# A change to a kernel

A Trainium2 kernel in raw Bass. Each change is traced through the code before it is run; then its result is given, and at the end why.

## The inputs

From the reference program:

~~~python
D_MODEL = 1024
BATCH = 1
SEQ = 512
DEPTH = 2
N_MIXERS = 2
CHUNK = 128
GMLP_WIDTH = D_MODEL
GMLP_GROUPS = 8
GMLP_GROUP_DIM = GMLP_WIDTH // GMLP_GROUPS
RWKV_HEAD = 64
RWKV_HEADS = D_MODEL // RWKV_HEAD
DECAY_LORA = 64
AAA_LORA = 64
MV_LORA = 32
GATE_LORA = 160
D_FF = 4 * D_MODEL
N_A = (DEPTH + 1) // 2
N_B = DEPTH // 2
N_VRES = max(N_B - 1, 0)
ALPHA = (2.0 * DEPTH) ** 0.25
BETA = (8.0 * DEPTH) ** -0.25
LN_EPS = 1e-5
GN_EPS = 64e-5
kernel_name = 'hybrid_gmlp_rwkv7_deepnorm_trunk'
~~~

The reference program's inputs, by name, type and shape:

~~~text
x: float32 [1, 512, 1024]
ln1_g: float32 [2, 1024]
ln1_b: float32 [2, 1024]
ln2_g: float32 [2, 1024]
ln2_b: float32 [2, 1024]
ffn_w1: float32 [2, 1024, 4096]
ffn_w2: float32 [2, 4096, 1024]
gm_w_in: float32 [1, 1024, 2048]
gm_vn_g: float32 [1, 1024]
gm_vn_b: float32 [1, 1024]
gm_ws: float32 [1, 8, 128, 128]
gm_bs: float32 [1, 8, 128]
gm_w_out: float32 [1, 1024, 1024]
rw_mu: float32 [1, 6, 1024]
rw_w_rkv: float32 [1, 3, 1024, 1024]
rw_w0: float32 [1, 1024]
rw_w1: float32 [1, 1024, 64]
rw_w2: float32 [1, 64, 1024]
rw_a0: float32 [1, 1024]
rw_a1: float32 [1, 1024, 64]
rw_a2: float32 [1, 64, 1024]
rw_g1: float32 [1, 1024, 160]
rw_g2: float32 [1, 160, 1024]
rw_k_k: float32 [1, 1024]
rw_k_a: float32 [1, 1024]
rw_r_k: float32 [1, 16, 64]
rw_gn_g: float32 [1, 1024]
rw_gn_b: float32 [1, 1024]
rw_w_o: float32 [1, 1024, 1024]
rw_v0: float32 [0, 1024]
rw_v1: float32 [0, 1024, 32]
rw_v2: float32 [0, 32, 1024]
~~~

## The kernel

This version passes the check below. Parts that the changes do not touch are left out, as marked.

~~~python
import math
from contextlib import ExitStack
import concourse.bass as bass
from concourse import mybir
P = 128
SLOTS = 4
LN_EPS = 1e-5
GN_EPS = 64e-5
BASE = 8
LEVELS = (8, 16, 32, 64)
ALU = mybir.AluOpType
ACT = mybir.ActivationFunctionType
AX = mybir.AxisListType
F32 = mybir.dt.float32
F32R = mybir.dt.float32r
class Tally:
    def __init__(self, sem):
        self.sem, self.n = sem, 0
    def inc(self, instruction):
        instruction.then_inc(self.sem, 1)
# ... lines 21 to 26 left out
    def nth(self, per_step, k):
        return self.i * (2 * per_step) + (self.c * per_step + k)
    def loaded(self):
        return self.i * 16 + (self.c // 2 + 1) * 16
def trunk(nc, x, ln1_g, ln1_b, ln2_g, ln2_b, ffn_w1, ffn_w2, gm_w_in, gm_vn_g, gm_vn_b, gm_ws, gm_bs,
          gm_w_out, rw_mu, rw_w_rkv, rw_w0, rw_w1, rw_w2, rw_a0, rw_a1, rw_a2, rw_g1, rw_g2, rw_k_k,
          rw_k_a, rw_r_k, rw_gn_g, rw_gn_b, rw_w_o, out):
    _, S, D = x.shape
    depth, _, FF = ffn_w1.shape
    GROUPS = gm_ws.shape[1]
    TT, KT, FT = S // P, D // P, FF // P
    ALPHA = (2.0 * depth) ** 0.25
    HALF = D // 2
    HEADS, N = rw_r_k.shape[1:]
    LORA, GLORA = rw_w1.shape[2], rw_g1.shape[2]
    HH = HEADS // 2
# ... lines 43 to 61 left out
    first_slab, first_act, at, act_at = {}, {}, 0, 0
    for name, kind, count, _ in stream:
        first_slab[name] = at
# ... lines 65 to 68 left out
    with ExitStack() as ctx:
# ... lines 70 to 80 left out
        def sem(name):
            return ctx.enter_context(nc.semaphore(name))
# ... lines 83 to 85 left out
        a_hi = sb("a_hi", [P, SLOTS, S], F32R)
# ... lines 87 to 94 left out
        ident = sb("ident", [P, P])
# ... lines 96 to 107 left out
        def over(name, shape):
            size = 4
            for n in shape[1:]:
                size *= n
            where, cursor[0] = cursor[0], cursor[0] + (size + 31) // 32 * 32
            assert cursor[0] <= cursor[1], name
            return sb(name, shape, at=where)
# ... lines 115 to 140 left out
        early = over("early", [P, 2, 4, HALF])
        late = over("late", [P, 2, 2, HALF])
        SIG, AA, KK, RR = range(4)
        GG, VV = range(2)
        tok_ar = over("tok_ar", [P, 2, HALF])
        tok_bk = over("tok_bk", [P, 2, 2, HALF])
        A_, R_, B_, K_ = range(4)
        turned4 = over("turned4", [P, 2, PAIRS, 4, P])
        kkn, p_mid, p_inv, p_prev, scratch, k_gain = (over(name, [P, HALF]) for name in
# ... lines 150 to 158 stand in the diff
        inv_t = over("inv_t", [P, 2, HH, P])
        inv = over("inv", [P, HH, P])
# ... lines 161 to 168 stand in the diff
        gn = sb("gn", [P, 2, D], at=place["gains"])
        mu = sb("mu", [P, 6, KT])
        mu_rows = sb("mu_rows", [6 * KT, P])
        halves = sb("halves", [P, 2])
        select = sb("select", [P, BASE])
        decays = sb("decays", [P, 2, PAIRS, 2])
        small = sb("small", [P, 9, HH])
        SQ, NORM, RNORM, YSUM, YVAR, YSTD, YR, BONUS = range(8)
        def inverse_of(half):
            growing = inv_t[:, half]
            stages = [("turn", gram[:, half, :, B_A, :], None, gram_t, "act", False)]
            for level in range(len(LEVELS)):
                stages += [("turn", growing, None, inv, "act", True),
                           ("left", level_n[level % 2], growing, left_inv, "act", False),
                           ("add", inv, left_inv, growing, "dve", True)]
# ... lines 184 to 190 left out
        bank = [ctx.enter_context(nc.psum_tensor(f"bank{b}", [P, S], F32)) for b in range(8)]
        raw_in = [sem(f"raw_in{j}") for j in range(SLOTS)]
        w_hi_ready, w_lo_ready, slab_used = sem("w_hi_ready"), sem("w_lo_ready"), sem("slab_used")
        a_hi_ready, a_lo_ready = sem("a_hi_ready"), sem("a_lo_ready")
        tile_summed = sem("tile_summed")
        bank_read = sem("bank_read")
        squared = sem("squared")
        v_read = sem("v_read")
        x_in = [sem(f"x_in{t}") for t in range(TT)]
        gains_in, ws_arrived, bs_arrived = sem("gains_in"), sem("ws_arrived"), sem("bs_arrived")
        ident_ready, ws_masked, wsT_summed, wsT_ready = sem("ident_ready"), sem("ws_masked"), sem("wsT_summed"), sem("wsT_ready")
        x_turned, xT_ready, xT_split = sem("x_turned"), sem("xT_ready"), sem("xT_split")
        var_ready, std_ready, x_ready, v_ready = sem("var_ready"), sem("std_ready"), sem("x_ready"), sem("v_ready")
        mixed, gated = sem("mixed"), sem("gated")
        dve_done, pool_done = sem("dve_done"), sem("pool_done")
        stored = sem("stored")
        lora_in, rw_in, gn_in = sem("lora_in"), sem("rw_in"), sem("gn_in")
        lora_mixed, lora_used, lora_summed, low_ready = sem("lora_mixed"), sem("lora_used"), sem("lora_summed"), sem("low_ready")
        bank_projected, proj_read = sem("bank_projected"), sem("proj_read")
        stage_out = [sem("stage_out0"), sem("stage_out1")]
        x_mixed, ones_ready, masks_ready, state_zero = sem("x_mixed"), sem("ones_ready"), sem("masks_ready"), sem("state_zero")
        early_in, late_in = [sem("early_in0"), sem("early_in1")], [sem("late_in0"), sem("late_in1")]
        late_used = sem("late_used")
        cum_summed, lx_ready, exp_ready = sem("cum_summed"), sem("lx_ready"), sem("exp_ready")
        kk_scaled, kk_squared, ss_ready, norm_ready, k_ready = (
            sem("kk_scaled"), sem("kk_squared"), sem("ss_ready"), sem("norm_ready"), sem("k_ready"))
# ... lines 217 to 222 stand in the diff
            sem("start_ready"), sem("x_summed"), sem("xs_ready"), sem("u_summed"), sem("us_ready"))
        mu_in, mu_turned, mu_ready = sem("mu_in"), sem("mu_turned"), sem("mu_ready")
        y_summed, s_summed, state_ready = sem("y_summed"), sem("s_summed"), sem("state_ready")
        yc_ready, yq_ready, yvar_ready, ystd_ready, yr_ready, bonus_ready, y_done = (
            sem("yc_ready"), sem("yq_ready"), sem("yvar_ready"), sem("ystd_ready"), sem("yr_ready"),
# ... lines 228 to 234 stand in the diff
            with engine.Fori(0, (STEPS - 2) // 2) as i:
                for c in (1, 2):
                    iteration(Step(i, c), Step(i, c - 1), Step(i, c + 1))
            iteration(Step(0, STEPS - 1), Step(0, STEPS - 2), None)
        block = ctx.enter_context(nc.Block())
        @block.sync
        def _(sp):
            def load(name, source, i, j):
                n0 = first_slab[name]
                if n0 + j >= SLOTS or not isinstance(i, int) or i > 0:
                    sp.wait_ge(w_lo_ready, i * SLOTS + (n0 + j - SLOTS + 1))
# ... lines 246 to 248 left out
                sp.dma_start(dst, source(i * SLOTS + j)).then_inc(raw_in[j], 16)
            def load_early(t, half):
                sp.dma_start(early[:, half, :, :],
                             proj[0:4, t, :, half * HALF:(half + 1) * HALF].rearrange("u p n -> p u n")
# ... lines 253 to 257 left out
            for name, _, count, source in stream:
                if count == KT:
                    for i in range(count // SLOTS):
                        for j in range(SLOTS):
                            if (name, i, j) == ("v", 0, 1):
                                for t in range(TT):
                                    sp.dma_start(x_tok[:, t, :], x[0, t * P:(t + 1) * P, :]).then_inc(x_in[t], 16)
                            if (name, i, j) == ("rw_out", 0, 1):
                                for z in range(2):
                                    sp.wait_ge(stage_out[z], 16 * 5 * TT // 2)
                                load_early(0, 0)
                                load_early(0, 1)
                                for z in range(2):
                                    sp.wait_ge(stage_out[z], 16 * 6 * TT // 2)
                                load_late(0, 0)
                                load_late(0, 1)
                                with sp.Fori(1, TT) as t:
                                    for half in range(2):
                                        sp.wait_ge(bonus_ready, t * 2 + (half - 1))
# ... lines 277 to 283 stand in the diff
                            sp.dma_start(mu_rows[:], rw_mu[0].rearrange("m (k p) -> (m k) p", p=P)).then_inc(mu_in, 16)
                            sp.dma_start(bs_all[:], gm_bs.partition_broadcast(P).rearrange("p a g t -> p (a g) t")
                                         ).then_inc(bs_arrived, 16)
                            for half, vector in enumerate((gm_vn_g, gm_vn_b)):
                                sp.dma_start(gains[:, half, :], vector.partition_broadcast(P).rearrange("p a n -> p (a n)")
                                             ).then_inc(gains_in, 16)
                        if (name, i) == ("key", 0):
                            sp.wait_ge(slab_used, first_slab["key"])
                            for row, vector in ((k_k, rw_k_k), (k_a, rw_k_a),
                                                (r_k, rw_r_k.rearrange("a h n -> a (h n)"))):
                                sp.dma_start(row[:], vector.partition_broadcast(P).rearrange("p a n -> p (a n)")
                                             ).then_inc(rw_in, 16)
                            sp.wait_ge(x_ready, 2 * TT)
                            for g, vector in enumerate((rw_gn_g, rw_gn_b)):
                                sp.dma_start(gn[:, g, :], vector.partition_broadcast(P).rearrange("p a n -> p (a n)")
                                             ).then_inc(gn_in, 16)
                else:
                    for j in range(SLOTS):
                        load(name, source, 0, j)
                    if name == "down0":
                        sp.wait_ge(slab_used, first_slab["down0"])
# ... lines 305 to 310 left out
                        for i in range(1, count // SLOTS):
                            for j in range(SLOTS):
                                load(name, source, i, j)
                            for dst, small_source in small_loads[2 * (i - 1):2 * i]:
                                sp.dma_start(dst, small_source).then_inc(lora_in, 16)
# ... lines 316 to 319 left out
            for t in range(TT):
                sp.wait_ge(x_ready, 3 * TT + t + 1)
                sp.dma_start(out[0, t * P:(t + 1) * P, :], x_tok[:, t, :]).then_inc(stored, 16)
            sp.wait_ge(stored, 16 * TT)
        @block.gpsimd
        def _(pool):
            nc.gpsimd.memset(ident[:], 0.0).then_inc(pool_done, 1)
# ... lines 327 to 375 left out
            def level_of(q, level):
                if level == 0:
                    pool.wait_ge(base_linked, q.nth(4 + 2 * (BASE - 1), 4))
# ... lines 379 to 387 left out
            def scale_k(n):
                now, gain = early[:, n.half], k_a[:, n.half * HALF:(n.half + 1) * HALF]
# ... lines 390 to 397 left out
                nc.gpsimd.tensor_tensor(now[:, KK, :], now[:, KK, :], k_gain[:], ALU.add).then_inc(k_ready, 1)
            def bonus_terms(n):
# ... lines 400 to 405 left out
                nc.gpsimd.tensor_tensor(rk[:], rk[:], r_k[:, col], ALU.mult).then_inc(rk_ready, 1)
            def finish(s):
# ... lines 408 to 417 left out
                link(1, nc.gpsimd.tensor_tensor(heads(bonus_v[:]), heads(late[:, half, VV, :]),
                                                per_head(BONUS + half), ALU.mult))
                pool.wait_ge(yr_ready, s.nth(1, 1))
                link(2, nc.gpsimd.tensor_tensor(heads(yc[:]), heads(yc[:]), per_head(YR), ALU.mult))
                link(3, nc.gpsimd.tensor_tensor(yc[:], yc[:], gn[:, 0, col], ALU.mult))
                link(4, nc.gpsimd.tensor_tensor(yc[:], yc[:], gn[:, 1, col], ALU.add))
                link(5, nc.gpsimd.tensor_tensor(yc[:], yc[:], bonus_v[:], ALU.add))
                nc.gpsimd.tensor_tensor(y_tok[:, s.t, col], yc[:], late[:, half, GG, :], ALU.mult
                                        ).then_inc(late_used, 1)
            def iteration(q, s, n):
# ... lines 428 to 431 left out
                level_of(q, 2)
                level_of(q, 3)
                if s:
                    finish(s)
                if n:
# ... lines 437 to 445 stand in the diff
            def load_gains(q, g, b):
                act.wait_ge(x_ready if q > 1 else v_ready, max(q - 1, 1) * TT)
                nc.scalar.dma_start(gains[:, 0, :], g.partition_broadcast(P).rearrange("p a n -> p (a n)")
                                    ).then_inc(gains_in, 16)
                nc.scalar.dma_start(gains[:, 1, :], b.partition_broadcast(P).rearrange("p a n -> p (a n)")
                                    ).then_inc(gains_in, 16)
            def round_weights(i, j, n0):
                n0, j = n0 + j // SLOTS * SLOTS, j % SLOTS
                act.wait_ge(raw_in[j], i * 16 + 16 * (n0 // SLOTS + 1))
                if not isinstance(i, int) or n0 + i * SLOTS >= SLOTS:
                    act.wait_ge(slab_used, i * SLOTS + (n0 + j - SLOTS + 1))
                nc.scalar.activation(w_hi[:, j, :], raw[:, j, :], ACT.Copy).then_inc(w_hi_ready, 1)
            AHEAD = 2
            def ahead(i, j, n0):
                if isinstance(i, int) and n0 + i * SLOTS + j + AHEAD >= SLABS:
                    return
                round_weights(i, j + AHEAD, n0)
            def row_product(name, count, source, wait_source=None, begun=0):
                n0 = first_slab[name]
                def left(i, j):
                    if isinstance(i, int) and i * SLOTS + j < begun:
                        return
                    if wait_source is not None:
                        wait_source(i * SLOTS + j)
                    nc.scalar.activation(a_hi[:, j, :], source(i * SLOTS + j), ACT.Copy).then_inc(a_hi_ready, 1)
                def group(i):
                    for j in range(SLOTS):
                        ahead(i, j, n0)
                        left(i, j)
                group(0)
                if count > 2 * SLOTS:
                    with act.Fori(1, count // SLOTS - 1) as i:
                        group(i)
                i = count // SLOTS - 1
                ahead(i, 0, n0)
                for j in range(SLOTS):
                    left(i, j)
                    if j == SLOTS - 2:
                        ahead(i, 1, n0)
            def next_weights(name, count):
                for j in range(AHEAD, SLOTS):
                    ahead(count // SLOTS - 1, j, first_slab[name])
# ... lines 488 to 515 left out
            nc.scalar.activation(a_hi[:, 0, :], xT[:, 0, PAD:], ACT.Copy).then_inc(a_hi_ready, 1)
            round_weights(0, 1, 0)
            row_product("v", KT, lambda k: xT[:, k, PAD:], begun=1)
            for t in range(TT):
                if t < TT - 1:
                    act.wait_ge(tile_summed, t + 1)
                else:
                    next_weights("v", KT)
                    act.wait_ge(slab_used, first_slab["u"])
# ... lines 525 to 527 left out
            for f in range(KT):
# ... lines 529 to 532 left out
                act.wait_ge(slab_used, n0 + f + 1)
                nc.scalar.activation(uT[:, f, :], bank[f % SLOTS][:], ACT.Gelu).then_inc(bank_read, 1)
                if f == 3:
                    for h in range(2):
                        act.wait_ge(wsT_summed, h + 1)
                        nc.scalar.activation(wsT[:, 4 * h:4 * h + 4, :], bank[6 + h][:].rearrange("p (g t) -> p g t", t=P),
                                             ACT.Copy).then_inc(wsT_ready, 1)
# ... lines 540 to 543 left out
            row_product("gm_out", KT, lambda k: gatedT[:, k, :], lambda k: act.wait_ge(gated, 2 * k + 2))
            finish_norm("gm_out", KT, 1, 1, True)
            def mlp(layer):
                n0 = first_slab[f"up{layer}"]
                def up_body(i, j, further=True):
                    act.wait_ge(slab_used, i * SLOTS + (n0 + j + 1))
# ... lines 550 to 557 left out
                for j in range(SLOTS):
                    up_body(FT // SLOTS - 1, j, j < AHEAD)
                    if j < 2:
                        nc.scalar.activation(a_hi[:, j, :], big[:, j, :], ACT.Copy).then_inc(a_hi_ready, 1)
# ... lines 562 to 568 left out
            nc.scalar.activation(low_a[0:LORA, :], bank[5][0:LORA, :], ACT.Copy).then_inc(low_ready, 1)
            nc.scalar.activation(low_g[:], bank[6][:], ACT.Sigmoid).then_inc(low_ready, 1)
            nc.scalar.activation(low_gb[:], bank[7][0:GLORA - P, :], ACT.Sigmoid).then_inc(low_ready, 1)
            def projected(u, t, function, weights=None):
                z = u * TT + t
                if z >= 2:
                    act.wait_ge(stage_out[z % 2], 16 * (z // 2))
# ... lines 576 to 579 left out
                nc.scalar.dma_start(proj[(SIG, AA, 4 + GG, KK, RR, 4 + VV)[u], t], stage[:, z % 2, :]).then_inc(stage_out[z % 2], 16)
# ... lines 581 to 583 left out
            def norm_of(n):
                act.wait_ge(ss_ready, n.nth(1, 1))
                nc.scalar.activation(small[:, NORM, :], small[:, SQ, :], ACT.Sqrt).then_inc(norm_ready, 1)
            products = ("key", "receptance", "value")
            def left_operand(u, k):
                act.wait_ge(x_mixed, u * KT + k + 1)
                nc.scalar.activation(a_hi[:, k % SLOTS, :], mix[:, k % SLOTS, :], ACT.Copy).then_inc(a_hi_ready, 1)
# ... lines 591 to 596 left out
            for u, name in enumerate(products):
# ... lines 598 to 608 left out
                for t in range(TT):
                    if t < TT - 1:
                        act.wait_ge(tile_summed, row_products.index(name) * (TT - 1) + t + 1)
                    else:
# ... lines 613 to 615 left out
                        act.wait_ge(slab_used, n0 + KT)
# ... lines 617 to 624 left out
            def copy_x(s):
                act.wait_ge(x_summed, s.nth(1, 1))
                nc.scalar.activation(xs[:], bank[4][:], ACT.Copy).then_inc(xs_ready, 1)
            def copy_u(s):
                act.wait_ge(u_summed, s.nth(1, 1))
                nc.scalar.activation(us[:], bank[5][:], ACT.Copy).then_inc(us_ready, 1)
            def square_y(s):
                act.wait_ge(yc_ready, s.nth(1, 1))
                nc.scalar.activation(xs[:], yc[:], ACT.Square).then_inc(yq_ready, 1)
            def std_y(s):
                act.wait_ge(yvar_ready, s.nth(1, 1))
                nc.scalar.activation(small[:, YSTD, :], small[:, YVAR, :], ACT.Sqrt).then_inc(ystd_ready, 1)
            def iteration(q, s, n):
                for p in range(PAIRS):
                    act.wait_ge(turned_summed, q.nth(PAIRS, p + 1))
                    nc.scalar.activation(turned4[:, q.half, p].rearrange("p a t -> p (a t)"), bank[4 + p][:],
                                         ACT.Copy).then_inc(turned_ready, 1)
                for z in range(STAGES):
                    if z in ON_ACT:
                        for g in range(2):
                            act.wait_ge(inv_summed, q.nth(2 * STAGES, 2 * z + g + 1))
                            nc.scalar.activation(inverse[q.half][z][3][:, 4 * g:4 * g + 4, :],
                                                 bank[2 * (z % 2) + g][:].rearrange("p (h t) -> p h t", t=P), ACT.Copy
# ... lines 648 to 658 left out
                        norm_of(n)
                    if s and z == 8:
                        std_y(s)
            decays_of(Step(0, 0))
            for z in range(2):
# ... lines 664 to 689 stand in the diff
            finish_norm("down1", FT, 4, None)
        @block.vector
        def _(dve):
            done = Tally(dve_done)
            def then(instruction):
# ... lines 695 to 699 left out
            def low_of(i, j, m0, source):
                dve.wait_ge(a_hi_ready, i * SLOTS + (m0 + j + 1))
                nc.vector.tensor_tensor(a_lo[:, j, :], source(i * SLOTS + j), a_hi[:, j, :].bitcast(F32),
                                        ALU.subtract).then_inc(a_lo_ready, 1)
            def groups(count, body):
                if count == KT:
                    for i in range(count // SLOTS):
                        for j in range(SLOTS):
                            body(i, j)
                else:
                    with dve.Fori(0, count // SLOTS) as i:
                        for j in range(SLOTS):
                            body(i, j)
            def normalise(y, var_before, result):
# ... lines 714 to 723 left out
                nc.vector.scalar_tensor_tensor(y, y, rstd[:, 0:1], gains[:, 1, :],
                                               ALU.mult, ALU.add).then_inc(result, 1)
            def residual_norm(name, which, times, split=True):
                dve.wait_ge(gains_in, 32 * (which + 2))
                product = [s[0] for s in stream if s[1] == "rows"].index(name)
                for t in range(TT):
                    if t < TT - 1:
                        dve.wait_ge(tile_summed, product * (TT - 1) + t + 1)
                    else:
                        dve.wait_ge(slab_used, first_slab[name] + dict((s[0], s[2]) for s in stream)[name])
# ... lines 734 to 786 left out
            def mlp(layer, up_before):
                def square(i, j):
                    dve.wait_ge(bank_read, i * SLOTS + (up_before + j + 1))
                    nc.vector.tensor_tensor(big[:, i * SLOTS + j, :], relu[:, j % 2, :], relu[:, j % 2, :],
                                            ALU.mult).then_inc(squared, 1)
# ... lines 792 to 823 left out
            for u, (name, which) in enumerate((("key", K_MIX), ("receptance", R_MIX), ("value", V_MIX))):
                m0 = first_act[name]
                def mix_slab(k):
                    if u * KT + k >= SLOTS:
                        dve.wait_ge(a_lo_ready, m0 + k - SLOTS + 1)
# ... lines 829 to 831 left out
                for k in range(KT):
                    low_of(k // SLOTS, k % SLOTS, m0, lambda k: mix[:, k % SLOTS, :])
# ... lines 834 to 837 left out
            def by_head(ap):
                return ap.rearrange("p (h n) -> p h n", n=N)
            def per_head(k):
                return small[:, k, :].unsqueeze(2).broadcast_to([P, HH, N])
            def prep_link(n, k, instruction):
                instruction.then_inc(prep_linked, 1)
# ... lines 844 to 850 stand in the diff
                                        ALU.mult).then_inc(kk_scaled, 1)
            def sum_kk(n):
                dve.wait_ge(kk_squared, n.nth(1, 1))
                nc.vector.tensor_reduce(small[:, SQ, :], by_head(scratch[:]), AX.X, ALU.add).then_inc(ss_ready, 1)
            def decay_before(n):
                dve.wait_ge(cum_summed, n.nth(1, 1))
                nc.vector.scalar_tensor_tensor(p_prev[:], early[:, n.half, SIG, :], -DECAY, bank[4][:],
                                               ALU.mult, ALU.add).then_inc(lx_ready, 1)
            def normalise_kk(n):
                dve.wait_ge(norm_ready, n.nth(1, 1))
                prep_link(n, 1, nc.vector.tensor_scalar(small[:, NORM, :], small[:, NORM, :], 1e-12, None, ALU.max))
                prep_link(n, 2, nc.vector.reciprocal(small[:, RNORM, :], small[:, NORM, :]))
                prep_link(n, 3, nc.vector.tensor_tensor(by_head(kkn[:]), by_head(kkn[:]), per_head(RNORM), ALU.mult))
            def scale_b(n):
                prep_link(n, 4, nc.vector.scalar_tensor_tensor(scratch[:], kkn[:], -1.0, early[:, n.half, AA, :],
                                                               ALU.mult, ALU.mult))
            def decay_ab(n):
                dve.wait_ge(exp_ready, n.nth(4, 2))
                nc.vector.tensor_tensor(tok_ar[:, A_, :], kkn[:], p_prev[:], ALU.mult).then_inc(tok_ready, 1)
                dve.wait_ge(exp_ready, n.nth(4, 3))
                nc.vector.tensor_tensor(tok_bk[:, n.half, 0, :], scratch[:], p_inv[:], ALU.mult).then_inc(tok_ready, 1)
            def decay_kr(n):
                now = early[:, n.half]
                dve.wait_ge(k_ready, n.nth(1, 1))
                dve.wait_ge(exp_ready, n.nth(4, 3))
                nc.vector.tensor_tensor(tok_bk[:, n.half, 1, :], now[:, KK, :], p_inv[:], ALU.mult).then_inc(tok_ready, 1)
                dve.wait_ge(exp_ready, n.nth(4, 4))
                nc.vector.tensor_tensor(tok_ar[:, R_, :], now[:, RR, :], p_mid[:], ALU.mult).then_inc(tok_ready, 1)
            def sum_bonus(n):
                dve.wait_ge(rk_ready, n.nth(1, 1))
                nc.vector.tensor_reduce(small[:, BONUS + n.half, :], by_head(rk[:]), AX.X, ALU.add
                                        ).then_inc(bonus_ready, 1)
            def start_of(s):
                for e in range(2):
                    rows_, cols_ = slice(e * N, (e + 1) * N), slice(e * N, (e + 1) * N)
                    nc.vector.tensor_tensor(start[rows_, :, cols_], state[rows_, s.half, :, cols_],
                                            decays[rows_, s.half, :, 0:1].broadcast_to([N, PAIRS, N]), ALU.mult
                                            ).then_inc(start_ready, 1)
            def state_behind(s):
                dve.wait_ge(s_summed, s.nth(1, 1))
# ... lines 891 to 911 stand in the diff
                dve.wait_ge(ystd_ready, s.nth(1, 1))
                nc.vector.reciprocal(small[:, YR, :], small[:, YSTD, :]).then_inc(yr_ready, 1)
            def four_heads(mask):
                return mask[:].unsqueeze(1).broadcast_to([P, 4, P])
            def iteration(q, s, n):
                if s:
                    start_of(s)
                for h in range(HH):
                    dve.wait_ge(gram_summed, q.nth(HH, h + 1))
                    nc.vector.tensor_tensor(gram[:, q.half, h, :, :].rearrange("p (g a) t -> p g a t", a=2),
                                            bank[4 + h % 4][:].rearrange("p (g a t) -> p g a t", g=2, a=2),
                                            keep_before[:].unsqueeze(1).broadcast_to([P, 2, 2, P]),
                                            ALU.mult).then_inc(gram_ready, 1)
                def link(k, instruction):
                    instruction.then_inc(base_linked, 1)
                    dve.wait_ge(base_linked, q.nth(4 + 2 * (BASE - 1), k))
                for g in range(2):
                    four = slice(4 * g, 4 * g + 4)
                    dve.wait_ge(gram_ready, q.nth(HH, 4 * g + 4))
# ... lines 931 to 949 left out
                for g in range(2):
                    four = slice(4 * g, 4 * g + 4)
                    nc.vector.tensor_tensor(
# ... lines 953 to 955 left out
                        ALU.mult).then_inc(base_ready, 1)
# ... lines 957 to 984 left out
            first_step, last_step = Step(0, 0), Step(0, STEPS - 1)
# ... lines 986 to 992 left out
            dve.wait_ge(slab_used, first_slab["rw_out"])
            then(nc.vector.memset(state[:], 0.0))
            then(nc.vector.memset(start[:], 0.0))
            then(nc.vector.tensor_reduce(select[:], ident[:].rearrange("p (m j) -> p j m", j=BASE), AX.X, ALU.add))
            for c in range(BASE):
                here = select[:, c:c + 1].broadcast_to([P, HH])
                then(nc.vector.tensor_copy(terms[:, :, c, c], here))
                if c == 0:
                    then(nc.vector.tensor_copy(block_inv[:, :, 0], here))
            for z in range(2):
# ... lines 1003 to 1016 stand in the diff
            then(nc.vector.tensor_tensor(yc[:], yc[:], gn[:, 0, col], ALU.mult))
# ... lines 1018 to 1024 stand in the diff
        @block.tensor
        def _(pe):
            def slab_arrived(n):
                pe.wait_ge(w_hi_ready, n + 1)
                pe.wait_ge(w_lo_ready, n + 1)
            def row_tile(j, t, start, stop):
                tok = slice(t * P, (t + 1) * P)
                for a, ws in ((a_hi, (w_hi, w_lo)), (a_lo, (w_hi,))):
                    for w in ws:
                        for h in range(2):
                            last = nc.tensor.matmul(bank[2 * t + h][:], a[:, j, tok], w[:, j, h * HALF:(h + 1) * HALF],
                                                    start=start and a is a_hi and w is w_hi,
# ... lines 1037 to 1043 stand in the diff
                    pe.wait_ge(w_lo_ready, i * SLOTS + (n0 + j + 1))
                    pe.wait_ge(a_hi_ready, i * SLOTS + (m0 + j + 1))
                    pe.wait_ge(a_lo_ready, i * SLOTS + (m0 + j + 1))
                def group(i, start):
                    for j in range(SLOTS):
                        arrived(i, j)
                        for t in first_tiles if start and j == 0 else range(TT):
                            if start and j == 0 and bank_free is not None:
# ... lines 1052 to 1058 stand in the diff
                for t in range(TT):
                    for j in range(SLOTS):
                        if t == 0:
                            arrived(count // SLOTS - 1, j)
                        last = row_tile(j, t, False, j == SLOTS - 1)
                        if t == TT - 1:
                            last.then_inc(slab_used, 1)
                        if turning is not None and t >= 2 and j == 1:
                            turn_x(turning, t - 2)
                    if t < TT - 1:
                        last.then_inc(tile_summed, 1)
                if turning is not None and not split_turns:
                    for t in range(2, TT):
                        turn_x(turning, t)
            def column_slab(i, j, n0, tokens=slice(0, S), used=True):
# ... lines 1074 to 1082 left out
                if used:
                    last.then_inc(slab_used, 1)
# ... lines 1085 to 1109 left out
            for f in range(KT):
# ... lines 1111 to 1115 left out
                if f == 2:
# ... lines 1117 to 1123 left out
                    nc.tensor.transpose(bank[5][:, 0:6 * KT], mu_rows[:], ident[0:6 * KT, 0:6 * KT]).then_inc(mu_turned, 1)
# ... lines 1125 to 1173 left out
            for u, name in enumerate(("key", "receptance", "value")):
                row_product(name, KT, None, lambda t: pe.wait_ge(proj_read, 8 * (u + 2) + 2 * t + 2))
# ... lines 1176 to 1186 left out
            def interactions(q):
# ... lines 1188 to 1195 left out
                for p in range(PAIRS):
                    pe.wait_ge(turned_ready, q.nth(PAIRS, p + 1))
                    for e in range(2):
                        h = 2 * p + e
                        pe.wait_ge(turned_ready, q.nth(PAIRS, h % 4 + 1))
                        if h >= 4:
                            pe.wait_ge(gram_ready, q.nth(HH, h - 3))
# ... lines 1203 to 1232 left out
            def state_change(s):
                pe.wait_ge(us_ready, s.nth(1, 1))
                for p in range(PAIRS):
                    c = slice(p * P, (p + 1) * P)
                    nc.tensor.matmul(bank[6][:, c], tok_bk[:, s.half, 0, c], us[:, c], start=p == 0, stop=False,
                                     skip_group_check=True)
                    last = nc.tensor.matmul(bank[6][:, c], tok_bk[:, s.half, 1, c], late[:, s.half, VV, c],
                                            start=False, stop=True, skip_group_check=True)
                last.then_inc(s_summed, 1)
            def y_product(s):
# ... lines 1243 to 1251 left out
                last.then_inc(y_summed, 1)
            def iteration(q, s, n):
                interactions(q)
                for z, (what, left, right, _, _, next_to_last) in enumerate(inverse[q.half]):
                    for g in range(2):
                        if z == 0:
                            pe.wait_ge(gram_ready, q.nth(HH, 4 * g + 4))
# ... lines 1259 to 1268 left out
                        for h in range(4 * g, 4 * g + 4):
                            dst = bank[2 * (z % 2) + g][:, (h % 4) * P:(h % 4 + 1) * P]
                            if what == "turn":
                                last = nc.tensor.transpose(dst, left[:, h, :], ident[:])
# ... lines 1273 to 1280 left out
                    nc.tensor.matmul(bank[2][:], keep_block[:], spread[:].rearrange("p j h c -> p (j h c)"),
                                     start=True, stop=True).then_inc(replicated, 1)
                    if s:
                        u_product(s)
                        state_change(s)
                    if n:
                        log_decays(n)
                    if s:
                        y_product(s)
            pe.wait_ge(proj_read, 8 * 5 + 6)
            log_decays(Step(0, 0))
# ... lines 1292 to 1315 stand in the diff
        "rw_g2", "rw_k_k", "rw_k_a", "rw_r_k", "rw_gn_g", "rw_gn_b", "rw_w_o"]
def kernel(**inputs):
    import numpy as np
    import concourse.bacc as bacc
    from concourse.bass_utils import run_bass_kernel_spmd
# ... lines 1321 to 1330 left out
~~~

## The check

Each version is built for the chip and then run in the instruction-level simulator with its race detector on. The run must end, and the outputs must be finite and agree with the reference within bounds. A version can fail by a data race, a semaphore race, a deadlock, NaN or inf, wrong values, a read of memory that it has not written, or a refusal by the build. The simulator fills memory that was never written with NaN and refuses most reads of bytes that still belong to an earlier tile.

## Change 1, to the kernel above

~~~diff
--- before.py
+++ after.py
@@ -150,9 +150,9 @@
                                                   ("kkn", "p_mid", "p_inv", "p_prev", "scratch", "k_gain"))
         gram_t = over("gram_t", [P, HH, P])
         in_block = over("in_block", [P, HH, P])
-        left_inv = over("left_inv", [P, HH, P])
         block_n = over("block_n", [P, HH, BASE])
-        spread = over("spread", [P, BASE, HH, BASE])
+        xs, yc, bonus_v = (over(name, [P, HALF]) for name in ("xs", "yc", "bonus_v"))
+        rk = bonus_v
         cursor[:] = place["raw"] + D * 4, place["x_tok"]
         gram = over("gram", [P, 2, HH, 4, P])
         B_A, B_R, K_A, K_R = range(4)
@@ -161,8 +161,9 @@
         level_n = [over("level_n", [P, HH, P]), in_block]
         block_inv = over("block_inv", [P, HH, BASE])
         terms = over("terms", [P, HH, BASE, BASE])
-        xs, us, yc, bonus_v = (over(name, [P, HALF]) for name in ("xs", "us", "yc", "bonus_v"))
-        rk = bonus_v
+        left_inv = over("left_inv", [P, HH, P])
+        spread = over("spread", [P, BASE, HH, BASE])
+        us = over("us", [P, HALF])
         start = over("start", [P, PAIRS, P])
         y_tok = over("y_tok", [P, TT, D])
         yT = sb("yT", [P, KT, S], at=place["early"])
@@ -217,6 +218,7 @@
         tok_ready, rk_ready, turned_summed, turned_ready = sem("tok_ready"), sem("rk_ready"), sem("turned_summed"), sem("turned_ready")
         gram_summed, gram_ready, base_ready = sem("gram_summed"), sem("gram_ready"), sem("base_ready")
         spread_ready, replicated, base_linked = sem("spread_ready"), sem("replicated"), sem("base_linked")
+        state_moved = sem("state_moved")
         level_ready, k_linked = sem("level_ready"), sem("k_linked")
         inv_summed, inv_copied, inv_added = sem("inv_summed"), sem("inv_copied"), sem("inv_added")
         start_ready, x_summed, xs_ready, u_summed, us_ready = (
@@ -228,7 +230,7 @@
             sem("bonus_ready"), sem("y_done"))
         prep_linked, end_linked, pool_linked, rk_scaled = (
             sem("prep_linked"), sem("end_linked"), sem("pool_linked"), sem("rk_scaled"))
-        y_turned, yT_ready = sem("y_turned"), sem("yT_ready")
+        y_turned, yT_ready = [sem("y_turned0"), sem("y_turned1")], [sem("yT_ready0"), sem("yT_ready1")]
         STEPS = 2 * TT
         def steps(engine, iteration):
             iteration(Step(0, 0), None, Step(0, 1))
@@ -277,7 +279,7 @@
                                         load_early(t, half)
                                         sp.wait_ge(late_used, t * 2 + (half - 1))
                                         load_late(t, half)
-                                sp.wait_ge(y_summed, STEPS)
+                                sp.wait_ge(y_summed, STEPS - 1)
                             load(name, source, i, j)
                         if (name, i) == ("v", 0):
                             sp.dma_start(ws_in[:], gm_ws[0].rearrange("g t s -> t g s")).then_inc(ws_arrived, 16)
@@ -437,9 +439,11 @@
                     bonus_terms(n)
             pool.wait_ge(a_lo_ready, first_act["value"] + KT)
             scale_k(Step(0, 0))
-            pool.wait_ge(slab_used, first_slab["rw_out"])
+            for z in range(2):
+                pool.wait_ge(stage_out[z], 16 * 6 * TT // 2)
             bonus_terms(Step(0, 0))
             steps(pool, iteration)
+            pool.wait_ge(y_summed, STEPS)
             low_groups(first_slab["rw_out"] // SLOTS, SLABS // SLOTS)
         @block.scalar
         def _(act):
@@ -664,26 +668,46 @@
                 act.wait_ge(stage_out[z], 16 * 6 * TT // 2)
             steps(act, iteration)
             last_step = Step(0, STEPS - 1)
-            def turned_y(t):
-                for h in range(2):
-                    act.wait_ge(y_turned, 2 * t + h + 1)
-                    nc.scalar.activation(yT[:, 4 * h:4 * h + 4, t * P:(t + 1) * P],
-                                         bank[2 * t + h][:].rearrange("p (k t) -> p k t", t=P), ACT.Copy
-                                         ).then_inc(yT_ready, 1)
+            def turned_y(t, h):
+                act.wait_ge(y_turned[h], t + 1)
+                nc.scalar.activation(yT[:, 4 * h:4 * h + 4, t * P:(t + 1) * P],
+                                     bank[2 * t + h][:].rearrange("p (k t) -> p k t", t=P), ACT.Copy
+                                     ).then_inc(yT_ready[h], 1)
             copy_x(last_step)
-            turned_y(0)
+            ahead(KT // SLOTS - 1, AHEAD, first_slab["value"])
+            turned_y(0, 0)
+            turned_y(0, 1)
             copy_u(last_step)
-            turned_y(1)
+            turned_y(1, 0)
+            turned_y(1, 1)
+            turned_y(2, 0)
+            turned_y(2, 1)
+            turned_y(3, 0)
+            act.wait_ge(yT_ready[0], TT)
+            act.wait_ge(y_summed, STEPS)
+            def left_y(k):
+                nc.scalar.activation(a_hi[:, k % SLOTS, :], yT[:, k, :], ACT.Copy).then_inc(a_hi_ready, 1)
+            left_y(0)
             square_y(last_step)
+            ahead(KT // SLOTS - 1, AHEAD + 1, first_slab["value"])
+            left_y(1)
             std_y(last_step)
-            turned_y(2)
-            act.wait_ge(y_summed, STEPS)
-            next_weights("value", KT)
-            turned_y(3)
+            ahead(0, 0, first_slab["rw_out"])
+            left_y(2)
+            ahead(0, 1, first_slab["rw_out"])
+            left_y(3)
+            turned_y(3, 1)
+            act.wait_ge(yT_ready[1], TT)
+            ahead(0, 2, first_slab["rw_out"])
+            ahead(0, 3, first_slab["rw_out"])
             act.wait_ge(late_used, STEPS)
             load_gains(3, ln1_g[1:2], ln1_b[1:2])
-            act.wait_ge(yT_ready, 2 * TT)
-            row_product("rw_out", KT, lambda k: yT[:, k, :])
+            ahead(1, 0, first_slab["rw_out"])
+            left_y(4)
+            left_y(5)
+            left_y(6)
+            ahead(1, 1, first_slab["rw_out"])
+            left_y(7)
             finish_norm("rw_out", KT, 3, 3, True)
             load_gains(4, ln2_g[1:2], ln2_b[1:2])
             mlp(1)
@@ -844,7 +868,7 @@
                 dve.wait_ge(prep_linked, n.nth(4, k))
             def end_link(s, k, instruction):
                 instruction.then_inc(end_linked, 1)
-                dve.wait_ge(end_linked, s.nth(5, k))
+                dve.wait_ge(end_linked, s.nth(3, k))
             def scale_kk(n):
                 dve.wait_ge(early_in[n.half], n.loaded())
                 nc.vector.tensor_tensor(kkn[:], early[:, n.half, KK, :], k_k[:, n.half * HALF:(n.half + 1) * HALF],
@@ -891,21 +915,21 @@
                 for e in range(2):
                     rows_, cols_ = slice(e * N, (e + 1) * N), slice(e * N, (e + 1) * N)
                     now = state[rows_, s.half, :, cols_]
-                    end_link(s, e + 1, nc.vector.tensor_tensor(
-                        now, bank[6][rows_, :].rearrange("p (a v) -> p a v", v=P)[:, :, cols_],
-                        start[rows_, :, cols_], ALU.add))
+                    nc.vector.tensor_tensor(now, bank[6][rows_, :].rearrange("p (a v) -> p a v", v=P)[:, :, cols_],
+                                            start[rows_, :, cols_], ALU.add).then_inc(state_moved, 1)
+                    dve.wait_ge(state_moved, s.nth(2, e + 1))
                     nc.vector.tensor_tensor(now, now, decays[rows_, s.half, :, 1:2].broadcast_to([N, PAIRS, N]),
                                             ALU.mult).then_inc(state_ready, 1)
                 dve.wait_ge(state_ready, s.nth(2, 2))
             def centre_y(s):
                 dve.wait_ge(y_summed, s.nth(1, 1))
-                end_link(s, 3, nc.vector.tensor_reduce(small[:, YSUM, :], by_head(bank[7][:]), AX.X, ALU.add))
-                end_link(s, 4, nc.vector.tensor_scalar(small[:, YSUM, :], small[:, YSUM, :], 1.0 / N, None, ALU.mult))
+                end_link(s, 1, nc.vector.tensor_reduce(small[:, YSUM, :], by_head(bank[7][:]), AX.X, ALU.add))
+                end_link(s, 2, nc.vector.tensor_scalar(small[:, YSUM, :], small[:, YSUM, :], 1.0 / N, None, ALU.mult))
                 nc.vector.tensor_tensor(by_head(yc[:]), by_head(bank[7][:]), per_head(YSUM), ALU.subtract
                                         ).then_inc(yc_ready, 1)
             def variance_y(s):
                 dve.wait_ge(yq_ready, s.nth(1, 1))
-                end_link(s, 5, nc.vector.tensor_reduce(small[:, YVAR, :], by_head(xs[:]), AX.X, ALU.add))
+                end_link(s, 3, nc.vector.tensor_reduce(small[:, YVAR, :], by_head(xs[:]), AX.X, ALU.add))
                 nc.vector.tensor_scalar(small[:, YVAR, :], small[:, YVAR, :], 1.0 / N, GN_EPS, ALU.mult, ALU.add
                                         ).then_inc(yvar_ready, 1)
             def rstd_y(s):
@@ -1003,14 +1027,17 @@
                 dve.wait_ge(stage_out[z], 16 * 6 * TT // 2)
             steps(dve, iteration)
             start_of(last_step)
-            state_behind(last_step)
+            def low_y(k):
+                low_of(k // SLOTS, k % SLOTS, first_act["rw_out"], lambda k: yT[:, k, :])
             dve.wait_ge(late_used, STEPS - 1)
             centre_y(last_step)
             half, col = last_step.half, slice(last_step.half * HALF, (last_step.half + 1) * HALF)
             dve.wait_ge(gn_in, 32)
             then(nc.vector.tensor_tensor(by_head(bonus_v[:]), by_head(late[:, half, VV, :]), per_head(BONUS + half),
                                          ALU.mult))
+            low_y(0)
             variance_y(last_step)
+            low_y(1)
             rstd_y(last_step)
             dve.wait_ge(yr_ready, STEPS)
             then(nc.vector.tensor_tensor(by_head(yc[:]), by_head(yc[:]), per_head(YR), ALU.mult))
@@ -1018,7 +1045,8 @@
             then(nc.vector.tensor_tensor(yc[:], yc[:], gn[:, 1, col], ALU.add))
             then(nc.vector.tensor_tensor(yc[:], yc[:], bonus_v[:], ALU.add))
             nc.vector.tensor_tensor(y_tok[:, TT - 1, col], yc[:], late[:, half, GG, :], ALU.mult).then_inc(late_used, 1)
-            groups(KT, lambda i, j: low_of(i, j, first_act["rw_out"], lambda k: yT[:, k, :]))
+            for k in range(2, KT):
+                low_y(k)
             residual_norm("rw_out", 2, 3)
             mlp(1, KT + FT)
             residual_norm("down1", 3, None)
@@ -1037,7 +1065,7 @@
                                                     stop=stop and a is a_lo)
                 return last
             def row_product(name, count, turning=None, bank_free=None, split_turns=False,
-                            first_tiles=range(TT)):
+                            first_tiles=range(TT), begun=False):
                 n0, m0 = first_slab[name], first_act[name]
                 def arrived(i, j):
                     pe.wait_ge(w_hi_ready, i * SLOTS + (n0 + j + 1))
@@ -1052,7 +1080,8 @@
                                 bank_free(t)
                             last = row_tile(j, t, start and j == 0, False)
                         last.then_inc(slab_used, 1)
-                group(0, True)
+                if not begun:
+                    group(0, True)
                 if count > 2 * SLOTS:
                     with pe.Fori(1, count // SLOTS - 1) as i:
                         group(i, False)
@@ -1292,24 +1321,38 @@
             pe.wait_ge(proj_read, 8 * 6)
             steps(pe, iteration)
             last_step = Step(0, STEPS - 1)
-            def turn_y(t):
-                pe.wait_ge(late_used, 2 * t + 2)
-                for h in range(2):
-                    for k in range(4):
-                        last = nc.tensor.transpose(bank[2 * t + h][:, k * P:(k + 1) * P],
-                                                   y_tok[:, t, (4 * h + k) * P:(4 * h + k + 1) * P], ident[:])
-                    last.then_inc(y_turned, 1)
+            def turn_y(t, h):
+                pe.wait_ge(late_used, 2 * t + h + 1)
+                for k in range(4):
+                    last = nc.tensor.transpose(bank[2 * t + h][:, k * P:(k + 1) * P],
+                                               y_tok[:, t, (4 * h + k) * P:(4 * h + k + 1) * P], ident[:])
+                last.then_inc(y_turned[h], 1)
             x_product(last_step)
             pe.wait_ge(inv_added, 2 * len(ON_DVE) * STEPS)
-            turn_y(0)
+            turn_y(0, 0)
+            turn_y(0, 1)
             u_product(last_step)
-            turn_y(1)
-            state_change(last_step)
+            turn_y(1, 0)
+            turn_y(1, 1)
+            pe.wait_ge(us_ready, STEPS)
+            turn_y(2, 0)
+            turn_y(2, 1)
             y_product(last_step)
-            turn_y(2)
-            turn_y(3)
-            pe.wait_ge(yT_ready, 2 * TT)
-            row_product("rw_out", KT, 2, split_turns=True)
+            turn_y(3, 0)
+            for j in range(SLOTS):
+                slab_arrived(first_slab["rw_out"] + j)
+                pe.wait_ge(a_hi_ready, first_act["rw_out"] + j + 1)
+                pe.wait_ge(a_lo_ready, first_act["rw_out"] + j + 1)
+                for t in range(TT - 1):
+                    if j == 0:
+                        pe.wait_ge(yT_ready[0], t + 1)
+                        pe.wait_ge(yT_ready[1], t + 1)
+                    row_tile(j, t, j == 0, False)
+            turn_y(3, 1)
+            pe.wait_ge(yT_ready[1], TT)
+            for j in range(SLOTS):
+                row_tile(j, TT - 1, j == 0, False).then_inc(slab_used, 1)
+            row_product("rw_out", KT, 2, split_turns=True, begun=True)
             mlp(1, 2, 4 * TT, KT + FT, None)
 _INS = ["x", "ln1_g", "ln1_b", "ln2_g", "ln2_b", "ffn_w1", "ffn_w2", "gm_w_in", "gm_vn_g", "gm_vn_b", "gm_ws",
         "gm_bs", "gm_w_out", "rw_mu", "rw_w_rkv", "rw_w0", "rw_w1", "rw_w2", "rw_a0", "rw_a1", "rw_a2", "rw_g1",
~~~

### Trace

**Step 1. The hunks in order.**
- Region 1 loses `left_inv` and `spread` and gains `xs`, `yc`, `bonus_v`/`rk`. Region 2 does the opposite and keeps `us`.
- New semaphore `state_moved`. `y_turned` and `yT_ready` become pairs.
- SP's wait before raw slot 1 drops to `y_summed >= STEPS - 1`, which is 7.
- Pool waits on `stage_out` before the first `bonus_terms`, and on `y_summed >= STEPS` before the rw_out low parts.
- The ACT tail interleaves `turned_y(t, h)`, `left_y(k)` and `ahead`.
- `end_link` goes from 5 to 3 per step, and `state_behind` uses `state_moved`.
- The DVE tail drops `state_behind(last_step)` and spreads out `low_y(k)`.
- PE gets `begun`, transposes by half, no last `state_change`, and tiles 0 to 2 of the first four rw_out slabs before tile 3.

**Step 2. Space.** `left_inv` is 8*128*4 = 4096 B and `spread` is 8*8*8*4 = 2048 B, 6144 B together. `xs`, `yc` and `bonus_v` are 3*2048 = 6144 B. Both regions keep their totals, and `start` and `y_tok` keep their addresses. No assertion in `over` changes.

**Step 3. Does loading raw slots 1 to 3 at `y_summed` 7 hit live data?** Region 2 begins at `place["raw"] + D * 4`, and `gram` is first there. Each half is 8*4*128*4 = 16384 B; slots 1 to 3 are 12288 B, all inside `gram[:, 0]`. The last step is 7, half 1. Half 0 belongs to step 6, whose final PE use is `y_product` of step 6 inside iteration 7, which is the seventh increment. Its DVE readers feed the inverse consumed by that step's products. Half 1 starts beyond slot 3, so the lower wait covers what is overwritten.

**Step 4. ACT's early `w_hi` write.** `ahead(1, 2, value)` calls `round_weights(1, 4, n0)`, giving slot 0 and slab n0+8, the first rw_out slab. The placement lines are left out. If `w_hi` follows `raw`, slot 0 is the last 4096 B of `gram[:, 0]`, heads 6 and 7. It comes after `copy_x(last_step)`, whose `x_summed` 8 follows `y_product` of step 6 on PE, where the Trainium skill's TensorE page says matmuls complete in program order. Slot 1 would lie on half 1, but it is written after `act.wait_ge(y_summed, STEPS)`. Pool's `w_lo` writes could now start on the early `w_hi_ready`; the added `pool.wait_ge(y_summed, STEPS)` holds them.

**Step 5. The activation slots.** With the same natural order (raw, w_hi, w_lo, a_hi, a_lo), offsets from raw are: `level_n[0]` 49152, `block_inv` 53248, `terms` 53504, `left_inv` 55552, `spread` 59648, `us` 61696, `start` 63744, `y_tok` 65792. `a_hi` would be 49152 to 57344 and `a_lo` 57344 to 65536. The early `left_y` and `low_y` writes thus meet inversion buffers, `us` and `start`, all finished at `y_summed` 8, which both ACT and DVE await. `xs`, `yc` and `bonus_v`, still live, are now elsewhere. `y_tok`, still needed by `turn_y(3, 1)`, starts past `a_lo`. The unseen order is a residual risk.

**Step 6. Pool's first `rk` write in region 1.** It waits for 12 DMAs on each `stage_out`, all 24 projections. The last value projection follows `slab_used` n0+KT, so the mix slabs, the LoRA operands and the stage reads are finished. ACT and DVE use the same gate. Those DMAs need nothing later from Pool, so no cycle forms.

**Step 7. Chain counters.** `end_link` now has k = 1, 2 in `centre_y` and 3 in `variance_y`: step 7 reaches 24. `state_moved` uses `nth(2, e+1)`: step 1 (i=0, c=1) waits 3 and 4; step 6 (i=0, c=6) waits 12+1=13 and 14. Two increments per step match. No printed line waits for an eighth `s_summed`.

**Step 8. PSUM in the tail.** Banks 4 and 5 take `turn_y(2, 0)` and `turn_y(2, 1)`. Their readers `copy_x` and `copy_u` precede `us_ready` 8, which PE awaits. Bank 6 takes `turn_y(3, 0)`; its last reader is `state_behind` of step 6, before `start_of(last_step)` on DVE, which itself waits for `state_ready`. The body of `x_product` is left out, but its operand `start` comes from there. Bank 7 is read by `centre_y` and rewritten by `turn_y(3, 1)` only at `late_used` 8. Banks 0 and 1 still follow the unchanged `inv_added` wait.

**Step 9. Halves and counts.** `turn_y(t, h)` waits 2t+h+1: (0,0) waits 1, (2,1) waits 6, (3,0) waits 7, (3,1) waits 8. Each half is four blocks of 128, matching `HALF`. `left_y(0..3)` needs all tokens of h=0, given by `yT_ready[0]` 4; `left_y(4..7)` follows `yT_ready[1]` 4. `yT` is 16384 B, exactly `early`, whose readers precede the last `x_product`.

**Step 10. Is there a cycle?** DVE `centre_y` needs `y_summed` 8, given before PE's `turn_y(3, 0)`. ACT needs that turn, then does `left_y(0)`, `square_y`, slab 1, `left_y(1)`, `std_y`. DVE does `low_y(0)`, `variance_y`, `low_y(1)`, `rstd_y`; each wait finds its producer earlier on ACT. PE's slots 2 and 3 need `left_y(2)`, `left_y(3)` and `low_y(2)`, `low_y(3)`, none waiting for a new `slab_used`. ACT reaches `turned_y(3, 1)` before `ahead(0, 2)`, which waits `slab_used` n0+1. PE gives that after turning (3,1). SP's second group needs only Pool's `w_lo_ready`. No cycle closes.

**Step 11. Slot reuse.** The rounding order is rw_out slabs 0, 1, 2, 3, 4, 5, 6, 7. `ahead(1, 0)` waits n0+3, covering `left_y(4)` to `left_y(6)` in slots 0 to 2; `ahead(1, 1)` waits n0+4 before `left_y(7)`. `low_y(4..7)` rides on `a_hi_ready`. `slab_used` rises only after tile 3, so tiles 0 to 2 have been read too.

**Step 12. Accumulation.** Tiles 0 to 2 start at j=0 in banks 0 to 5, after `yT_ready` t+1. Tile 3 starts after its transposes in banks 6 and 7; ACT's read of bank 6 precedes `a_hi_ready`, and bank 7 is gated by `yT_ready[1]` 4. `begun` skips only group 0, and the second group continues with start false. Every slab is added once per tile.

**Step 13. Forecast.** No fault was found. The riskiest new accesses are the weight and activation writes over a live last step. They are closed by `act.wait_ge(y_summed, STEPS)`, Pool's same wait, and slots 1 to 3 lying inside `gram[:, 0]`. The unseen placement order leaves some doubt, but a pass is expected.

Verdict before the run: it passes the check (chance of passing: 86 in 100).

### Result

The version passed the check.

## Why change 1 passed

A near version failed with a data race:

~~~text
RaceCondition: Single-core race (core 0)
WRITE(bonus_v_114) without proper synchronization with prior op READ(stage_97) that updates stage_out1 to 176, but this WRITE only waited on stage_out1 >= 160. The prior op is SDMA packets on HWDGE queue of Activation (qActDynamicHW) engines 0,1,2,3,4,5,6,7,8,9,10,11,12,13,14,15 (#25 on engine 0).
Prior Instruction I-1630 : ACT DMACopy wait:S[proj_read]>=44 out=[dt.float32@proj_set+2752512:[[1024, 128], [1, 1024]]] in=[dt.float32@stage_97_set+1024:[[2048, 128], [1, 1024]]] queue=qActDynamicHW mode=Copy oob_is_err=True cce_op=AluOpType.bypass single_packet=False ant_dge_precooked=True  update:S[stage_out1]+=16
[cut]
~~~

From that version to this one:

~~~diff
--- before.py
+++ after.py
@@ -219,4 +219,5 @@
         gram_summed, gram_ready, base_ready = sem("gram_summed"), sem("gram_ready"), sem("base_ready")
         spread_ready, replicated, base_linked = sem("spread_ready"), sem("replicated"), sem("base_linked")
+        state_moved = sem("state_moved")
         level_ready, k_linked = sem("level_ready"), sem("k_linked")
         inv_summed, inv_copied, inv_added = sem("inv_summed"), sem("inv_copied"), sem("inv_added")
@@ -439,5 +440,6 @@
             pool.wait_ge(a_lo_ready, first_act["value"] + KT)
             scale_k(Step(0, 0))
-            pool.wait_ge(slab_used, first_slab["rw_out"])
+            for z in range(2):
+                pool.wait_ge(stage_out[z], 16 * 6 * TT // 2)
             bonus_terms(Step(0, 0))
             steps(pool, iteration)
@@ -867,5 +869,5 @@
             def end_link(s, k, instruction):
                 instruction.then_inc(end_linked, 1)
-                dve.wait_ge(end_linked, s.nth(5, k))
+                dve.wait_ge(end_linked, s.nth(3, k))
             def scale_kk(n):
                 dve.wait_ge(early_in[n.half], n.loaded())
@@ -914,7 +916,7 @@
                     rows_, cols_ = slice(e * N, (e + 1) * N), slice(e * N, (e + 1) * N)
                     now = state[rows_, s.half, :, cols_]
-                    end_link(s, e + 1, nc.vector.tensor_tensor(
-                        now, bank[6][rows_, :].rearrange("p (a v) -> p a v", v=P)[:, :, cols_],
-                        start[rows_, :, cols_], ALU.add))
+                    nc.vector.tensor_tensor(now, bank[6][rows_, :].rearrange("p (a v) -> p a v", v=P)[:, :, cols_],
+                                            start[rows_, :, cols_], ALU.add).then_inc(state_moved, 1)
+                    dve.wait_ge(state_moved, s.nth(2, e + 1))
                     nc.vector.tensor_tensor(now, now, decays[rows_, s.half, :, 1:2].broadcast_to([N, PAIRS, N]),
                                             ALU.mult).then_inc(state_ready, 1)
@@ -922,11 +924,11 @@
             def centre_y(s):
                 dve.wait_ge(y_summed, s.nth(1, 1))
-                end_link(s, 3, nc.vector.tensor_reduce(small[:, YSUM, :], by_head(bank[7][:]), AX.X, ALU.add))
-                end_link(s, 4, nc.vector.tensor_scalar(small[:, YSUM, :], small[:, YSUM, :], 1.0 / N, None, ALU.mult))
+                end_link(s, 1, nc.vector.tensor_reduce(small[:, YSUM, :], by_head(bank[7][:]), AX.X, ALU.add))
+                end_link(s, 2, nc.vector.tensor_scalar(small[:, YSUM, :], small[:, YSUM, :], 1.0 / N, None, ALU.mult))
                 nc.vector.tensor_tensor(by_head(yc[:]), by_head(bank[7][:]), per_head(YSUM), ALU.subtract
                                         ).then_inc(yc_ready, 1)
             def variance_y(s):
                 dve.wait_ge(yq_ready, s.nth(1, 1))
-                end_link(s, 5, nc.vector.tensor_reduce(small[:, YVAR, :], by_head(xs[:]), AX.X, ALU.add))
+                end_link(s, 3, nc.vector.tensor_reduce(small[:, YVAR, :], by_head(xs[:]), AX.X, ALU.add))
                 nc.vector.tensor_scalar(small[:, YVAR, :], small[:, YVAR, :], 1.0 / N, GN_EPS, ALU.mult, ALU.add
                                         ).then_inc(yvar_ready, 1)
~~~

The easiest place to break is Pool's first `rk` write. `rk` is `bonus_v`, and this change moves it into the first region, where the message shows its bytes meeting `stage`. The near version put only a `slab_used` wait directly in front of `bonus_terms(Step(0, 0))`, whose own waits are left out. That orders PE's slabs, not ACT's projection DMAs. The message names a read of `stage` that brings `stage_out1` to 176, while the `bonus_v` write had waited for 160. The 11th DMA on that semaphore, z = 21 (the value projection of tile 1), was still unordered. The new loop waits for `16 * 6 * TT // 2` = 192 on both semaphores, so all 24 DMAs have read their source. The rule comes from the message, and the DMA page agrees: only the full count means landed. Before the change `rk` lay in the second region; the place of `stage` is left out, but that version passed with the `slab_used` gate.

The chain counter changed for another reason. With `state_behind(last_step)` gone, `nth(5, 3)` at step 7 would ask for 38 where 35 + 1 = 36 increments exist, a likely hang behind the race (not run). `state_moved` and `nth(3, k)` remove it: step 7 ends at 24 of 24.

On a chip. No chip run of this version is shown, and a pass in the simulator leaves that open.

The trace in hindsight. The forecast was right. Step 6 decided it: it put the moved `rk` behind all 24 projection DMAs, 12 on each `stage_out`, the very order the near version lacked. Step 7 closed the chain counts, reaching 24. Step 8 is false in one clause: "`start_of(last_step)` on DVE, which itself waits for `state_ready`". `start_of` prints no wait; the wait ends `state_behind`, earlier on the same DVE queue, so the conclusion stands. Steps 4 and 5 rested on a guessed placement order, and step 6 on left-out neighbours in the first region. The pass settles, for the simulator, that the early writes met nothing live; it does not show the layout.

To carry over. When a buffer moves onto bytes that an outgoing DMA reads, check that its first write waits for the full count of that DMA's semaphore. When a chain's links are removed for the last step only, recount its waits there.
